# A change to a kernel

A Trainium2 kernel in Tile. Each change is traced through the code before it is run; then its result is given, and at the end why.

## The inputs

From the reference program:

~~~python
D_MODEL = 1024
BATCH = 1
SEQ = 1024
DEPTH = 2
EPS = 1e-6
ROPE_THETA = 10000.0
MASK_VALUE = -1e30
DN_HEADS = 4
DN_DK = 128
DN_DV = 128
DN_CONV = 4
DN_CHUNK = 64
SC_CHANNELS = 512
SC_CONV = 3
HG_HEADS = 4
HG_DK = 128
HG_DV = 128
HG_CHUNK = 64
SWA_PATTERNS = ((128, 1), (512, 4), (2048, 16))
SWA_HEADS = 4
SWA_DH = 128
FFN_HIDDEN = -(-8 * D_MODEL // (3 * 256)) * 256
DN_W = DN_HEADS * DN_DK
DN_VW = DN_HEADS * DN_DV
AB_SPLITS = (2 * DN_W + DN_VW, DN_VW, DN_HEADS, DN_HEADS, SC_CHANNELS, SC_CHANNELS, SC_CHANNELS)
AB_IN = sum(AB_SPLITS)
AB_OUT = DN_VW + SC_CHANNELS
HG_W = HG_HEADS * HG_DK
HG_VW = HG_HEADS * HG_DV
SWA_W = len(SWA_PATTERNS) * SWA_HEADS * SWA_DH
CD_SPLITS = (HG_W, HG_W, HG_VW, HG_VW, SWA_W, SWA_W, SWA_W)
CD_IN = sum(CD_SPLITS)
CD_OUT = HG_VW + SWA_HEADS * SWA_DH
N_EVEN = (DEPTH + 1) // 2
N_ODD = DEPTH // 2
kernel_name = 'hybrid_deltanet_shortconv_hgrn2_dilated_swa'
_drawn_inputs = setup_inputs
def setup_inputs(seed: int = 0) -> dict:
    key = jax.random.key(seed)
    keys = iter(jax.random.split(key, 24))
    f32 = jnp.float32
    def dense(shape, fan_in):
        return jax.random.normal(next(keys), shape, f32) * (fan_in ** -0.5)
    def gain(shape):
        return 1.0 + 0.02 * jax.random.normal(next(keys), shape, f32)
    x = jax.random.normal(next(keys), (BATCH, SEQ, D_MODEL), f32)
    norm_mix_g = gain((DEPTH, D_MODEL))
    norm_ffn_g = gain((DEPTH, D_MODEL))
    norm_final_g = gain((D_MODEL,))
    ab_w_in = dense((N_EVEN, D_MODEL, AB_IN), D_MODEL)
    dn_conv_w = dense((N_EVEN, DN_CONV, 2 * DN_W + DN_VW), DN_CONV)
    dn_a_log = jnp.log(jax.random.uniform(next(keys), (N_EVEN, DN_HEADS), f32, 1.0, 16.0))
    dt = jnp.exp(jax.random.uniform(next(keys), (N_EVEN, DN_HEADS), f32, math.log(1e-3), math.log(1e-1)))
    dn_dt_bias = dt + jnp.log(-jnp.expm1(-dt))
    dn_norm_g = gain((N_EVEN, DN_DV))
    sc_conv_w = dense((N_EVEN, SC_CONV, SC_CHANNELS), SC_CONV)
    ab_w_out = dense((N_EVEN, AB_OUT, D_MODEL), AB_OUT)
    cd_w_in = dense((N_ODD, D_MODEL, CD_IN), D_MODEL)
    hg_lower_bounds = 0.1 * jax.random.normal(next(keys), (N_ODD, HG_W), f32)
    hg_norm_g = gain((N_ODD, HG_DV))
    cd_w_out = dense((N_ODD, CD_OUT, D_MODEL), CD_OUT)
    ffn_w_gate = dense((DEPTH, D_MODEL, FFN_HIDDEN), D_MODEL)
    ffn_w_up = dense((DEPTH, D_MODEL, FFN_HIDDEN), D_MODEL)
    ffn_w_down = dense((DEPTH, FFN_HIDDEN, D_MODEL), FFN_HIDDEN)
    return {'x': x, 'norm_mix_g': norm_mix_g, 'norm_ffn_g': norm_ffn_g, 'norm_final_g': norm_final_g,
            'ab_w_in': ab_w_in, 'dn_conv_w': dn_conv_w, 'dn_a_log': dn_a_log, 'dn_dt_bias': dn_dt_bias,
            'dn_norm_g': dn_norm_g, 'sc_conv_w': sc_conv_w, 'ab_w_out': ab_w_out,
            'cd_w_in': cd_w_in, 'hg_lower_bounds': hg_lower_bounds, 'hg_norm_g': hg_norm_g,
            'cd_w_out': cd_w_out, 'ffn_w_gate': ffn_w_gate, 'ffn_w_up': ffn_w_up, 'ffn_w_down': ffn_w_down}
def setup_inputs(seed=0):
    import zlib
    import numpy as np
    out = dict(_drawn_inputs(seed))
    spreads = {}
    factors = {'norm_ffn_g': 3.262, 'norm_final_g': 2.998, 'dn_norm_g': 7.178, 'hg_norm_g': 8.0}
    for name, (base, spread) in spreads.items():
        noise = np.random.default_rng([zlib.crc32(name.encode()), seed]).standard_normal(out[name].shape)
        drawn = base * np.exp(spread * noise) if base else spread * noise
        out[name] = jnp.asarray(drawn.astype(out[name].dtype))
    for name, factor in factors.items():
        out[name] = (out[name] * factor).astype(out[name].dtype)
    return out
~~~

## The kernel

This version passes the check below. Parts that the changes do not touch are left out, as marked.

~~~python
from contextlib import ExitStack
import numpy as np
import concourse.bass as bass
import concourse.tile as tile
from concourse import mybir
from concourse._compat import with_exitstack
F32 = mybir.dt.float32
F32R = mybir.dt.float32r
I32 = mybir.dt.int32
AF = mybir.ActivationFunctionType
ALU = mybir.AluOpType
PSUM = bass.MemoryType.PSUM
# ... lines 13 to 17 left out
KT = DM // P
NH = 2
HT = 512
# ... lines 21 to 24 left out
KH = KT // 2
# ... lines 26 to 29 left out
R_MIX, R_FFN, R_FIN, R_CONV, R_SC, R_DNG, R_HGG, R_LB, R_ADT, R_END = 0, 16, 32, 40, 88, 100, 101, 102, 106, 114
# ... lines 31 to 41 left out
def hybrid_trunk_kernel(ctx: ExitStack, tc: tile.TileContext, x_t, w_all, w_down, w_ba, vecs, c_f, c_i, c_rope, out):
    nc = tc.nc
    V, S, G, T = nc.vector, nc.scalar, nc.gpsimd, nc.tensor
# ... lines 45 to 53 left out
    ring = ctx.enter_context(pool("ring", side="right"))
# ... lines 55 to 80 left out
        return ring.tile([P, 2, DM], F32R, tag="w", name="w", bufs=4)
# ... lines 82 to 85 left out
            raw = ring.tile([P, DM], F32, tag="raw", name="raw", bufs=2)
# ... lines 87 to 106 left out
    def hk(hn, z, k):
        return hn[k // KH][z][:, k % KH, :]
    def proj(w, hn, order=range(KT), o=None, first=True, last=True, late=False):
# ... lines 110 to 112 left out
    def quarter(pool_=None, name="hn"):
        p, n = (hnp, 8) if pool_ is None else (pool_, 6)
        return tuple(p.tile([P, KH, HT], F32R, tag="hn", name=name + "hl"[z], bufs=n) for z in range(2))
    hd = [[dr.tile([P, KT, HT], F32, name=f"hd{j}{i}") for i in range(NH)] for j in range(3)]
    cat = [[dr.tile([KT, P, HT], F32, name=f"cat{i}{j}") for j in range(NH)] for i in range(2)]
    class Trunk:
# ... lines 119 to 126 left out
        def begin(self, half, src, ds=range(KT)):
            self.h[half] = [self.hp.tile([P, KH, HT], F32, tag=f"h{half}{i}", name=f"h{half}{i}", bufs=1)
# ... lines 129 to 133 left out
        def at(self, half, d):
            return self.h[half][d // KH][:, d % KH, :]
# ... lines 136 to 150 left out
        def sums(self, half, cols=ALL, ahead=0):
# ... lines 152 to 187 left out
        def spread(self, r):
            n = r.shape[1]
            pb = psm()[:, 0:n * P]
            for j in range(n):
                T.transpose(pb[:, j * P:(j + 1) * P], r[:, j:j + 1].to_broadcast([P, P]), ident)
            return pb
        def save(self, half, d, dst):
            dma(dst[:, d, :], self.at(half, d))
        def scale(self, half, row, pb, ks=range(KT)):
            for k in ks:
                h = self.at(half, k)
                V.scalar_tensor_tensor(h, h, vec[:, row + k:row + k + 1], pb, op0=MULT, op1=MULT)
        def norm(self, half, row, dg=None):
            pb = self.spread(self.rms(half) if dg is None else dg)
            hn = [quarter(), quarter()]
            for k in range(KT):
                self.scale(half, row, pb, (k,))
# ... lines 205 to 209 left out
    def norm_first(tr, row, dg):
        pb = tr.spread(dg)
        b11, b21 = quarter(), quarter()
        for i, q in enumerate((b11, b21)):
            for k in (0, 2):
                tr.scale(0, row, pb, range(i * KH + k, i * KH + k + 2))
                splits(q, tr.h[0][i], ((k, k + 2),))
        return b11, b21
    class Up:
        def __init__(self, layer, left):
# ... lines 220 to 225 left out
            self.x, self.y, self.z, self.u2, self.g1, self.c22 = {}, {}, {}, {}, {}, {}
# ... lines 227 to 230 left out
        def raw(self, kind, f, spare=False):
            t = self.left.tile([P, DM], F32, tag="spare", name="raw", bufs=1) if spare else \
                ring.tile([P, DM], F32, tag="raw", name="raw", bufs=2)
            dma(t, self.source(kind, f))
            return t
# ... lines 236 to 248 left out
        def named(self, f, u, left, right):
            v = u.rearrange("p z (k c) -> p z k c", k=KT)
            for i, n in enumerate((left, right)):
                if n:
                    self.units[f][n] = tuple(v[:, z, i * KH:(i + 1) * KH] for z in range(2))
# ... lines 254 to 269 left out
        def prod(self, o, f, name, b, first=True, last=True, ks=range(KH), late=False):
# ... lines 271 to 298 left out
        def p6(self, f, t2):
            self.prod(self.x[f], f, "s2", t2, first=False)
            s = self.u2[f] = self.kept(f < 3, "u2")
# ... lines 302 to 317 left out
        def end12(self, f, b22):
# ... lines 319 to 322 left out
            V.tensor_tensor(h, self.u2.pop(f), z, op=ADD)
# ... lines 324 to 370 left out
        def run(self, tr, row, b11, b21, hx, close, left, right):
            E = mybir.EngineType
            with tc.manual_schedule(engines={E.PE, E.DVE, E.Activation, E.Pool}):
                b22, t3, t4 = self.turn(tr, row, b11, b21, hx, close, left, right)
# ... lines 375 to 426 left out
        def last_pair(self, b11, b21, b22, t1, t2, t3, t4, hx):
# ... lines 428 to 430 left out
                return self.left.tile([P, DM], F32, tag="spare", name="raw", bufs=1)
# ... lines 432 to 434 left out
                return ring.tile([P, DM], F32, tag="raw", name="raw", bufs=2)
# ... lines 436 to 439 left out
            def operand(p=None):
                raw, n = raws.pop(0)
                q = (p or hnp).tile([P, KH, HT], F32R, tag="hn", name="hidq", bufs=6 if p else 8)
# ... lines 443 to 496 left out
        def turn(self, tr, row, b11, b21, hx, close, left, right):
            def sub(eng, dst, x, y):
                eng.tensor_tensor(dst, x, y, op=SUB)
            xa = hx.tile([P, 2, DM], F32, tag="hn", name="xa", bufs=6)
            xu = hx.tile([P, 2, DM], F32R, tag="hn", name="xu", bufs=6)
            for i, kind in enumerate("gu"):
                dma(xa[:, i, :], self.source(kind, 1))
            ga, sa = xa[:, 0, :], xa[:, 1, :]
            w2 = self.raw("g", 2, True)
            u0, g0 = (ring.tile([P, DM], F32, tag="raw", name="raw", bufs=2) for _ in range(2))
            dma(g0, self.source("g", 0))
            dma(u0, self.source("u", 0))
            V.tensor_tensor(sa[:, HT:], sa[:, :HT], sa[:, HT:], op=ADD)
            sub(V, sa[:, :HT], sa[:, HT:], ga[:, :HT])
            split(xu[:, 0, :], xu[:, 1, :], sa)
            self.named(1, xu, "s2", "s1")
            self.part_a(0, g0)
            self.part_a(1, ga)
            self.part_a(2, w2)
            s = self.sums(g0, u0)
            sub(G, u0[:, :HT], g0[:, :HT], u0[:, :HT])
            sub(G, g0[:, HT:], g0[:, HT:], s[:, :HT])
            low = self.prepared(0, s, "s2", "s1")
            self.p1(0, b11)
            low()
# ... lines 522 to 526 left out
            pb = tr.spread(dg)
# ... lines 528 to 533 left out
            (a0, b0), (a1, b1) = tr.h[0], tr.h[1]
# ... lines 535 to 538 left out
            def comb(t, dst, x, y, between=lambda: None):
                for c in (lo, hi):
                    sub(V, dst[:, c, :], x[:, c, :], y[:, c, :])
# ... lines 542 to 547 left out
            def rest(t, src):
                for c in (lo, hi):
                    sub(V, t[1][:, c, :], src[:, c, :], t[0][:, c, :].bitcast(F32))
            tr.scale(1, row, pb, (0,))
            g = [self.snap(0)]
            low = self.prepared(0, u0, "s3", "a22")
            s = self.left.tile([P, DM], F32, tag="s", name="ws", bufs=1)
            sub(G, s[:, HT:], ga[:, HT:], sa[:, :HT])
            tr.scale(1, row, pb, (1, 2, 3))
            comb(t1, a0, a1, a0)
            low()
            u1 = self.raw("u", 1)
            tr.scale(1, row, pb, range(KH, KT))
            low = self.prepared(0, g0, None, "s4")
            low()
            u2 = self.raw("u", 2)
            sub(G, u1[:, :HT], ga[:, :HT], u1[:, :HT])
            rest(t1, a0)
# ... lines 566 to 568 left out
            comb(t2, a0, b1, a0)
            rest(t2, a0)
# ... lines 571 to 573 left out
            V.tensor_tensor(sa[:, HT:], u2[:, :HT], u2[:, HT:], op=ADD)
            sub(V, sa[:, :HT], sa[:, HT:], w2[:, :HT])
            low = self.prepared(2, sa, "s2", "s1")
            sub(G, w2[:, HT:], w2[:, HT:], sa[:, :HT])
            sub(G, u2[:, :HT], w2[:, :HT], u2[:, :HT])
            self.p6(0, t2)
            comb(t3, a1, b1, a1, low)
            self.p6(1, t2)
            rest(t3, a1)
            self.p5(2, t1, psg())
            low = self.prepared(1, u1, "s3", "a22")
            self.p6(2, t2)
            comb(t4, b0, b0, a0, low)
            rest(t4, b0)
            rest(b22, b1)
# ... lines 589 to 602 left out
            low = self.prepared(1, s, None, "s4", us[0])
            low()
            low = self.prepared(2, u2, "s3", "a22", us[1])
            low()
            self.add11(2, g[2])
            self.part(2, w2, None, "s4")
            a, b = self.raw("g", 3), self.raw("u", 3)
            low = self.prepared(3, a, "a11", "a12")
            self.end(0, t4, b22)
            low()
# ... lines 613 to 617 left out
    class Local(Up):
        def __init__(self, left):
# ... lines 620 to 622 left out
            self.b12 = dr.tile([P, KH, HT], F32, name="b12")
            self.units = {f: {} for f in range(len(PAIRS) + 1)}
            self.x, self.y, self.z, self.u2, self.g1, self.c22 = {}, {}, {}, {}, {}, {}
# ... lines 626 to 648 left out
        def silu2(self, f, half, d, x):
            th = self.right.tile([P, HT], F32, tag="sw", name="th", bufs=2)
            S.activation(th, x, AF.Tanh, scale=0.5)
# ... lines 652 to 665 left out
        def decay(self, f, step):
# ... lines 667 to 679 left out
            elif step == 2:
                S.activation(x, x, AF.Exp, scale=-1.0)
            elif step == 3:
                y, c = self.scratch("dy"), self.right.tile([P, HT], F32, tag="c", name="c", bufs=2)
                self.decays[u] += [y, c]
                S.activation(c, x, AF.Ln, scale=self.lb[:, h:h + 1], bias=1.0)
                S.activation(y, x, AF.Ln, scale=1.0, bias=1.0)
            else:
# ... lines 688 to 690 left out
                elif step == 5:
                    S.activation(y, y, AF.Exp, scale=-1.0)
# ... lines 693 to 759 left out
        def add12(self, f):
            h, z = self.u2.pop(f), self.z[f]
# ... lines 762 to 771 left out
        def run(self, tr, row, b11, b21, hx, close, left, right):
# ... lines 773 to 775 left out
            with tc.manual_schedule(engines=engines):
                b22, t3, t4 = self.turn(tr, row, b11, b21, hx, close, left, right)
# ... lines 778 to 798 left out
            n = f + 1
            self.p1(f, b11, True)
            self.copy22(f - 1)
            self.decay(f - 1, 2)
            self.decay(f - 1, 3)
            if not last:
                an = self.raw("g", n, n % 3 == 1)
            else:
                raws = [self.left.tile([P, DM], F32, tag="spare", name="raw", bufs=1),
                        ring.tile([P, DM], F32, tag="raw", name="raw", bufs=2)]
                for raw, j in zip(raws, (8, 9)):
                    dma(raw, w_all[W_AT["cd", j]])
            self.add22(f - 1)
            self.decay(f - 1, 4)
            self.part_b(f, self.s)
            self.sums_late(self.a, self.b, self.s)
            self.p2(f, b21, psm())
            g = self.snap(f)
            self.rope22(f - 1)
            self.decay(f - 1, 5)
            self.decay(f, 0)
            self.end21(f - 1, t4)
            self.add11(f)
            self.part_c(f, self.b)
            self.rope11(f)
            self.decay(f, 1)
            self.end12(f - 1, b22)
            self.p6(f, t2)
            self.rope21(f - 1)
            self.part_d(f, self.a)
            self.decay(f - 1, 6)
            if not last:
                bn = self.raw("u", n, n % 3 == 2)
            self.add12(f - 1)
            if not last:
                self.part_a(n, an)
            self.decay(f - 1, 7)
            self.store()
            self.p5(f, t1, psg())
            if last:
                self.lead_w = [unit(), unit()]
                split(self.lead_w[0][:, 0, :], self.lead_w[0][:, 1, :], raws[0])
                self.lead_raw = raws[1]
            self.rope12(f - 1)
            if not last:
                self.s = self.sums(an, bn)
                self.a, self.b = an, bn
            else:
                self.back = [ring.tile([P, DM], F32, tag="raw", name="raw", bufs=2) for _ in range(2)]
                for i, raw in enumerate(self.back):
                    dma(raw.rearrange("p (k t) -> p k t", k=2), self.b12[:, 2 * i:2 * i + 2, :])
            if f == 3:
                self.bounds()
            self.store()
            self.p7(f, t3)
        def early(self, hx):
            def sub(eng, dst, x, y):
                eng.tensor_tensor(dst, x, y, op=SUB)
            xa = hx.tile([P, 2, DM], F32, tag="hn", name="xa", bufs=6)
            xu = hx.tile([P, 2, DM], F32R, tag="hn", name="xu", bufs=6)
            u0, g0 = (ring.tile([P, DM], F32, tag="raw", name="raw", bufs=2) for _ in range(2))
            dma(g0, self.source("g", 0))
            for i, kind in enumerate("gu"):
                dma(xa[:, i, :], self.source(kind, 1))
            dma(u0, self.source("u", 0))
            w2 = self.raw("g", 2, True)
            ga, sa = xa[:, 0, :], xa[:, 1, :]
            self.part_a(0, g0)
            low1 = self.prepared(1, ga, "a11", "a12")
            V.tensor_tensor(sa[:, HT:], sa[:, :HT], sa[:, HT:], op=ADD)
            sub(V, sa[:, :HT], sa[:, HT:], ga[:, :HT])
            split(xu[:, 0, :], xu[:, 1, :], sa)
            self.named(1, xu, "s2", "s1")
            low2 = self.prepared(2, w2, "a11", "a12")
            s = self.sums(g0, u0)
            sub(G, u0[:, :HT], g0[:, :HT], u0[:, :HT])
            sub(G, g0[:, HT:], g0[:, HT:], s[:, :HT])
            low = self.prepared(0, s, "s2", "s1")
            self.begun = ga, sa, w2, u0, g0, (low1, low, low2)
        def turn(self, tr, row, b11, b21, hx, close, left, right):
# ... lines 879 to 894 stand in the diff
            self.p2(2, b21, psm())
            tr.short.close()
            self.snaps = left("snaps")
            (a0, b0), (a1, b1) = tr.h[0], tr.h[1]
            lo, hi = slice(0, 2), slice(2, 4)
            t1, b22 = quarter(name="t1"), quarter(name="b22")
            t2, t3, t4 = quarter(hx, "t2"), quarter(hx, "t3"), quarter(hx, "t4")
            self.t12 = t1, t2
            def comb(t, dst, x, y, between=lambda: None):
                for c in (lo, hi):
                    sub(V, dst[:, c, :], x[:, c, :], y[:, c, :])
                    high(t, dst, (c,))
                    if c is lo:
                        between()
            def high(t, src, cs=(lo, hi)):
                for c in cs:
                    S.copy(t[0][:, c, :], src[:, c, :])
            def rest(t, src):
                for c in (lo, hi):
                    sub(V, t[1][:, c, :], src[:, c, :], t[0][:, c, :].bitcast(F32))
            g = [self.snap(0)]
# ... lines 916 to 937 stand in the diff
            high(b22, b1)
# ... lines 939 to 949 stand in the diff
            self.p6(2, t2)
            comb(t4, b0, b0, a0, low)
            rest(t4, b0)
            rest(b22, b1)
            close()
            self.right = right("local")
            us = self.take()
            self.right.tile([P, 8], F32, name="pad")
            self.lb, self.omlb = (self.right.tile([P, 4], F32, name=n) for n in ("lb", "omlb"))
            self.lbe = self.right.tile([P, 8], F32, name="lbe")
            self.rmask = self.right.tile([P, HT], F32, name="rmask")
            self.table = self.right.tile([P, 2, T_LEN], F32, name="rope")
            dma(self.table, c_rope)
            dma(self.rmask, c_f[:, C_RM:C_END])
            self.p7(0, t3)
            self.copy22(0)
            self.add22(0)
# ... lines 967 to 972 stand in the diff
            self.add11(2)
            a = self.raw("g", 3)
            self.end21(0, t4)
            self.rope21(0)
            self.part(2, u2, "s3", "a22")
            b = self.raw("u", 3)
            self.end12(0, b22)
            self.add12(0)
            self.part(2, w2, None, "s4")
            self.end21(1, t4)
            self.rope21(1)
            self.part(3, a, "a11", "a12")
            self.end12(1, b22)
            self.add12(1)
            self.s = self.sums(a, b)
            while self.stores or self.adds:
                self.flush()
            self.p7(2, t3)
            self.a, self.b = a, b
            return b22, t3, t4
    def down(layer, up, tr, hx, hr, src, step, after):
        NK = NF // 2
        places = iter("hhxxxx" "hhhhxx" "hhxxxx" "hhhhxx" "hhxxxx" "xxhhhh")
        x = [up.bank, psm(), psm(), psm()]
        z = [psg(), psg(), psu(), psu()]
        def weights(src, n):
            w = unit()
            raw = ring.tile([P, DM], F32, tag="raw", name="raw", bufs=2)
            dma(raw[:, 0:n], src)
            split(w[:, 0, 0:n], w[:, 1, 0:n], raw[:, 0:n])
            return w
        def operand(src, i):
            n = min(2, NK - 2 * i)
            p, b = (hx, 6) if next(places) == "x" else (hnp, 8)
            q = p.tile([P, KH, HT], F32R, tag="hn", name="hidq", bufs=b)
            raw = hr.tile([P, 2, HT], F32, tag="hr", name="hr", bufs=2)
            dma(raw[:, 0:n], src[2 * i:2 * i + n].rearrange("f p t -> p f t"))
            split(q[:, 0:n, :], q[:, 2:2 + n, :], raw[:, 0:n])
            return q
        def add(half, d, o, cols=ALL, done=True):
            h = tr.at(half, d)[:, cols]
            with tc.high_priority(offset=100):
                V.tensor_tensor(h, h, o[:, cols], op=ADD)
            if done:
                after(half, d, cols)
        def last(part, d):
            a, b = slice(0, HT // 2), slice(HT // 2, HT)
            with tc.manual_schedule(engines={mybir.EngineType.PE, mybir.EngineType.DVE}):
                oa, ob = psu(), psm()
                part(oa, range(NK), a)
                add(1, d, oa, a)
                part(ob, range(3), b)
                parts = tr.sums(1, a)
                part(ob, range(3, 5), b)
                r = tr.inverse(*parts)
                part(ob, range(5, 8), b)
                pb = tr.spread(r)
                part(ob, range(8, NK), b)
                scaled(1, a, pb, ((0, 2),))
                add(1, d, ob, b)
                scaled(1, a, pb, ((2, 4), (4, 6)))
                r = tr.rms_direct(1, b)
                scaled(1, a, pb, ((6, 8),))
                scaled(1, b, tr.spread(r))
        def s1_done(q):
            if layer == 1 and q == 3:
                add(1, q, z[q], done=False)
        def s3_done(q):
            add(1, q + 4, x[q], done=False)
            add(1, q + 4, z[q])
        wd, sd = w_down[layer], up.sums_d
        b1, b2 = slice(0, NK), slice(NK, NF)
        products = (
            (wd[0, 0], up.hid[0, b1], x, True, lambda q: add(0, q, x[q], done=False)),
            (wd[0, 1], up.hid[0, b2], z, True, lambda q: add(0, q, z[q])),
            (sd[3], up.ts[0], z, True, s1_done),
            (sd[0], up.ts[1], x, False, lambda q: add(1, q, x[q], done=False)),
            (sd[2], up.ts[2], x, False, s3_done),
            (wd[1, 1], up.ts[3], x, False, lambda q: add(0, q + 4, x[q])),
            (sd[1], up.hid[1, b2], z, False, lambda q: add(1, q, z[q])))
        ops = {0: up.lead}
        for n, (w_src, _, banks, new, then) in enumerate(products):
# ... lines 1055 to 1062 left out
            for q in range(4):
# ... lines 1064 to 1083 left out
                if n < 4 and q % 2 == 0:
                    tr.load(n // 2, src[n // 2], range(n % 2 * KH + q, n % 2 * KH + q + 2))
# ... lines 1086 to 1091 left out
    def out_proj(name, cat_d, tr, src, order, half, hp, ahead=None):
        qs = {}
        for i, k in enumerate(order):
            if k // KH not in qs:
                qs[k // KH] = quarter()
# ... lines 1097 to 1111 left out
        if ahead:
            w = wload((name, 0), (name, 1))
            early = proj(wk(w, 0), qs, order[:KH], psu(), last=False)
# ... lines 1115 to 1117 left out
        for d0, n in ((0, 4), (4, 2), (6, 2)) if layer and not half else ((0, 2), (2, 2), (4, 2), (6, 2)):
# ... lines 1119 to 1127 left out
            for i, o in enumerate(os_):
                if early is not None:
                    o, early = proj(wk(now, 0), qs, order[KH:], early, first=False), None
# ... lines 1131 to 1136 left out
    def mixer_ab(hn, rb, hp, tr, first, later, second, close, wba, steps):
# ... lines 1138 to 1160 left out
        sums = psm()
# ... lines 1162 to 1183 left out
        ka, kb = range(KH), range(KH, KT)
# ... lines 1185 to 1200 left out
        os3.append(proj(wk(wvz, 0), hn[0], (0, 1), last=False))
        u, raw = later
# ... lines 1203 to 1205 left out
        proj(wk(wvz, 0), hn[0], (2,), os3[2], first=False, last=False)
        r = tr.inverse(*parts)
        proj(wk(wvz, 0), hn[0], (3, 4, 5), os3[2], first=False, last=False)
        pb = tr.spread(r)
        proj(wk(wvz, 0), hn[0], (6, 7), os3[2], first=False)
        second(0, (0, 1))
        S.copy(rb[0], pb)
# ... lines 1213 to 1224 left out
        proj(wk(wqk, 1), hn[1], range(1, KT), early[1, 1], first=False)
# ... lines 1226 to 1228 left out
        with ExitStack() as es:
# ... lines 1230 to 1237 left out
            def scalars():
                with ExitStack() as e2:
# ... lines 1240 to 1245 left out
                    S.activation(t1, t1, AF.Exp, scale=-1.0)
# ... lines 1247 to 1335 left out
            if True:
# ... lines 1337 to 1339 left out
                def conv_silu(h, which, w, half, carry, d):
# ... lines 1341 to 1346 left out
                    row = R_CONV + which * 4 + h
                    for j in range(4):
                        src = xp[:, j:j + HT]
                        wj = vec[:, row + 12 * j:row + 12 * j + 1]
# ... lines 1351 to 1355 left out
                    S.activation(th, a, AF.Tanh, scale=0.5)
# ... lines 1357 to 1492 left out
            def delta(yd, xd, load_al, load_cx):
# ... lines 1494 to 1566 left out
                def values(c):
# ... lines 1568 to 1571 left out
                    u2 = None
                    if c < 7:
                        u2 = bt("u2", bufs=1)
                        V.tensor_tensor(u2, v4(pu), hb(sca["cu"][:, c, :]), op=MULT)
                    u = bt("u", bufs=1)
                    S.copy(u, v4(pu))
                    uu[c] = u, u2
                def state(c):
                    cx, sp_, u2 = cxs[c], sts[c], uu[c][1]
                    p2 = psm()
                    for h in range(4):
                        T.matmul(p2[:, h * P:(h + 1) * P], cx[:, h, 0:P], u2[:, h, :], start=True, stop=True)
# ... lines 1584 to 1673 left out
    def mixer_cd(hn, hp, qkd, wv):
# ... lines 1675 to 1679 left out
        with ExitStack() as es:
# ... lines 1681 to 1686 left out
            def v_rows(w, tick, dst, tts=range(8)):
                v = [u.rearrange("p z (k e) -> p z k e", k=KH) for u in w]
                for tt in tts:
# ... lines 1690 to 1692 left out
                    mm3(o[:, 0:256], [(hk(hn[half], 0, k)[:, t], hk(hn[half], 1, k)[:, t], v[k // KH][:, 0, k % KH],
                                       v[k // KH][:, 1, k % KH]) for k in range(KT)])
# ... lines 1695 to 1712 left out
            def halves_of(w, half, tick):
                o = proj(w, hn[half], range(KH), last=False)
                tick(0.5)
                return proj(w, hn[half], range(KH, KT), o, first=False)
# ... lines 1717 to 1849 left out
            def hgrn_gates(tick):
                ws = [wload(("cd", 12 + 2 * i), ("cd", 13 + 2 * i)) for i in range(2)]
                for h in range(4):
                    for half in range(NH):
# ... lines 1854 to 1858 left out
                        S.activation(xg, halves_of(wk(ws[h // 2], h % 2), half, tick), AF.Tanh, scale=0.5)
# ... lines 1860 to 1909 left out
            class Attend:
# ... lines 1911 to 1921 left out
                def scores(self, n):
# ... lines 1923 to 1934 left out
                    for j, jj, m, z in self.blocks(n):
                        mk = swam if m == 2 else swam[:, P:]
                        nm = self.st[:, j, 0:1]
                        with tc.high_priority(offset=200):
                            V.tensor_tensor_reduce(s[:, z], o[:, z], mk, -SCALE, 3e38, ADD, MIN, nm)
                            S.activation(s[:, z], s[:, z], AF.Exp, scale=-1.0, bias=nm, accum_out=self.st[:, j, 1:2])
                def short_scores(self):
# ... lines 1942 to 1950 left out
                    for j in range(8):
                        z = slice(j * 64, (j + 1) * 64)
                        nm = self.st[:, j, 0:1]
                        with tc.high_priority(offset=200):
                            V.tensor_tensor_reduce(s[:, z], o[:, z], swam2, -SCALE, 3e38, ADD, MIN, nm)
                            S.activation(s[:, z], s[:, z], AF.Exp, scale=-1.0, bias=nm, accum_out=self.st[:, j, 1:2])
# ... lines 1957 to 2019 left out
            def combine(h, g, ol, sums):
# ... lines 2021 to 2033 left out
                S.activation(w3, w3, AF.Exp, scale=-1.0)
# ... lines 2035 to 2041 left out
                for p in range(1, 3):
                    for j in range(4):
                        x, w = t[p][:, j, 0:P], w3[:, p, j:j + 1]
                        S.activation(x, x, AF.Copy, scale=w)
# ... lines 2046 to 2128 left out
    tr = Trunk(es)
# ... lines 2130 to 2132 left out
    w0, w1 = ((unit(), ring.tile([P, DM], F32, tag="raw", name="raw", bufs=2)) for _ in range(2))
# ... lines 2134 to 2141 left out
    hn = [[quarter(), quarter()] for _ in range(NH)]
    rb = [hp.tile([P, HT], F32, name=f"rb{half}") for half in range(NH)]
    def scaled_in(half, d):
        x, g = tr.at(half, d), vec[:, R_MIX + d:R_MIX + d + 1]
        hi, lo = hk(hn[half], 0, d), hk(hn[half], 1, d)
        S.activation(hi, x, AF.Copy, scale=g)
        V.scalar_tensor_tensor(lo, x, g, hi.bitcast(F32), op0=MULT, op1=SUB)
    def second(step, ds=None, r=[]):
        if step < 2:
            for d in ds or range(KH * step, KH * step + KH):
# ... lines 2152 to 2161 left out
        u, raw = unit(), ring.tile([P, DM], F32, tag="raw", name="raw", bufs=2)
# ... lines 2163 to 2186 left out
        u, raw = w
# ... lines 2188 to 2197 left out
    ring.tile([P, 24], F32, name="pad")
# ... lines 2199 to 2209 left out
    def finish(half, dg):
        pb = tr.spread(dg)
        for k in range(KT):
            tr.scale(half, R_FIN, pb, (k,))
            if k % 2:
                dma(out[half, k - 1:k + 1].rearrange("k p t -> p k t"), tr.h[half][k // KH][:, k % KH - 1:k % KH + 1, :])
    def gain(half, d, cols=ALL):
        h = tr.at(half, d)[:, cols]
        S.activation(h, h, AF.Copy, scale=vec[:, R_FIN + d:R_FIN + d + 1])
    def scaled(half, cols, pb, ks=((0, 2), (2, 4), (4, 6), (6, 8))):
        for a, b in ks:
            h = tr.h[half][a // KH][:, a % KH:a % KH + b - a, cols]
            V.tensor_tensor(h, h, pb[:, None, :].to_broadcast([P, b - a, pb.shape[1]]), op=MULT)
            dma(out[half, a:b, :, cols].rearrange("k p t -> p k t"), h)
    for layer in range(2):
# ... lines 2225 to 2239 left out
        tr = Trunk(es)
        row = R_FFN + layer * KT
        if layer == 0:
            ahead[0] = tr
        for half in range(NH):
            steps = begun if half + layer == 0 else out_proj(("abo", "cdo")[layer], cat[layer][half], tr, residual[half],
                             ((4, 5, 6, 7, 0, 1, 2, 3), (0, 1, 2, 4, 5, 6, 3, 7))[layer], half, hp)
            for d, _ in enumerate(steps):
# ... lines 2248 to 2251 left out
                if half == 1 and d == 3:
                    b1 = norm_first(tr, row, dg)
        mes.close()
        hes = ExitStack()
        with ExitStack() as fes:
            hx = hes.enter_context(pool("hx"))
            up = Up(layer, fes.enter_context(pool("sums")))
            up.run(tr, row, *b1, hx, es.close, lambda n: fes.enter_context(pool(n)),
# ... lines 2260 to 2262 left out
        with ExitStack() as fes:
# ... lines 2264 to 2267 left out
            def after(half, d, cols):
                with tc.high_priority(offset=100):
                    tr.piece(half, d, cols=cols, n=(d + half * KH) % KT, alone=half == 1)
# ... lines 2271 to 2283 left out
        hn, residual = nxt, hd[1]
# ... lines 2285 to 2347 left out
~~~

## The check

Each version is built for the chip and then run in the instruction-level simulator with its race detector on. The run must end, and the outputs must be finite and agree with the reference within bounds. A version can fail by a data race, a semaphore race, a deadlock, NaN or inf, wrong values, a read of memory that it has not written, or a refusal by the build. The simulator fills memory that was never written with NaN and refuses most reads of bytes that still belong to an earlier tile. Tile gives a tile its slot at its first write; tiles of one tag take their slots in the order in which the code first writes them, while other ready work may be reordered; a deadlock over slots is found when the kernel is built.

## Change 1, to the kernel above

~~~diff
--- before.py
+++ after.py
@@ -879,16 +879,17 @@
             def sub(eng, dst, x, y):
                 eng.tensor_tensor(dst, x, y, op=SUB)
             ga, sa, w2, u0, g0, lows = self.begun
+            lows[0]()
+            lows[2]()
             self.p1(0, b11)
             parts = tr.sums(1)
             y = self.y[0] = psg()
             self.prod(y, 0, "a12", b21, last=False, ks=(0,))
             dg = tr.inverse(*parts)
-            lows[0]()
+            lows[1]()
             self.prod(y, 0, "a12", b21, first=False, ks=(1, 2, 3))
             pb = tr.spread(dg)
-            tr.scale(1, row, pb, (0,))
-            lows[2]()
+            tr.scale(1, row, pb, range(KH))
             self.p1(1, b11)
             self.p2(1, b21, psg())
             self.p1(2, b11)
@@ -916,22 +917,19 @@
             low = self.prepared(0, u0, "s3", "a22")
             s = self.left.tile([P, DM], F32, tag="s", name="ws", bufs=1)
             sub(G, s[:, HT:], ga[:, HT:], sa[:, :HT])
-            tr.scale(1, row, pb, (1, 2, 3))
             dma(self.b12, a1)
             comb(t1, a0, a1, a0)
-            lows[1]()
-            rest(t1, a0)
             low()
             u1 = self.raw("u", 1)
+            rest(t1, a0)
             tr.scale(1, row, pb, range(KH, KT))
             low = self.prepared(0, g0, None, "s4")
-            low()
-            u2 = self.raw("u", 2)
-            sub(G, u1[:, :HT], ga[:, :HT], u1[:, :HT])
             self.p5(0, t1, psm())
             self.p5(1, t1, psm())
             g.append(self.snap(1))
             comb(t2, a0, b1, a0)
+            low()
+            u2 = self.raw("u", 2)
             rest(t2, a0)
             self.add11(0)
             g.append(self.snap(2))
@@ -939,11 +937,10 @@
             V.tensor_tensor(sa[:, HT:], u2[:, :HT], u2[:, HT:], op=ADD)
             sub(V, sa[:, :HT], sa[:, HT:], w2[:, :HT])
             low = self.prepared(2, sa, "s2", "s1")
-            sub(G, w2[:, HT:], w2[:, HT:], sa[:, :HT])
-            sub(G, u2[:, :HT], w2[:, :HT], u2[:, :HT])
             self.p6(0, t2)
             comb(t3, a1, b1, a1, low)
             self.p6(1, t2)
+            sub(V, u1[:, :HT], ga[:, :HT], u1[:, :HT])
             rest(t3, a1)
             self.p5(2, t1, psg())
             low = self.prepared(1, u1, "s3", "a22")
@@ -967,6 +964,8 @@
             self.p7(1, t3)
             self.copy22(1)
             self.add22(1)
+            sub(V, w2[:, HT:], w2[:, HT:], sa[:, :HT])
+            sub(V, u2[:, :HT], w2[:, :HT], u2[:, :HT])
             self.add11(1)
             low = self.prepared(1, s, None, "s4", us)
             low()
~~~

### Trace

1. Hunks, in order.
 - Hunk 1 (`turn` of `Local`): `lows[0]()` and `lows[2]()` go ahead of `p1(0, b11)`. `lows[1]()` goes between the two `a12` products. The scale of half 1 covers k 0..3 at once. This touches units (ring tag "w"), `h[1]` and bank `pb`.
 - Hunk 2: the second scale call and the old `lows[1]()` go. `rest(t1, a0)` moves behind `u1 = self.raw("u", 1)`. The `s4` `low()` and the load of `u2` move behind `comb(t2, ...)`. The G subtraction into `u1` goes.
 - Hunk 3: the G subtractions into `w2` and `u2` go. The `u1` subtraction returns on V after `p6(1, t2)`.
 - Hunk 4: the `w2` and `u2` subtractions return on V after `add22(1)`. They read `sa`, which is in `xa` (pool `hx`, tag "hn", bufs=6).

2. Are the `lows` called before their sources exist? `early` builds `self.begun = ga, sa, w2, u0, g0, (low1, low, low2)`. All three closures therefore exist, and each is still called once. Index 0 is unit 1's `a11/a12`, index 2 is unit 2's, and index 1 is unit 0's `s2/s1`. Each call now comes no later than before relative to its product, so no product gains an unwritten low part.

3. Does the earlier `lows[1]()` harm tag "s"? The new `s`, named "ws", is first written by `sub(G, s[:, HT:], ga[:, HT:], sa[:, :HT])`. The old sums are now read before that line instead of after it. If both share the one slot, the release only comes earlier.

4. Scale of half 1: k 0..3 is `h[1][0]`, that is `a1`. `tr.scale(1, row, pb, range(KH))` precedes `dma(self.b12, a1)` and `comb(t1, a0, a1, a0)`, and k 4..7 still follow. Each k is scaled exactly once.

5. Ring tag "raw" has 2 slots, held by `u0` and `g0`. `u1` is loaded after the `low()` that reads `u0`. `u2` is loaded after the `low()` that reads `g0`, since both moved together. `u2` is first read in `V.tensor_tensor(sa[:, HT:], u2[:, :HT], u2[:, HT:], op=ADD)`, which still follows. No reader is left ahead of its load.

6. The `u1` subtraction on V: its consumer is `self.prepared(1, u1, "s3", "a22")`, two printed calls later. `ga` is not overwritten before that. Operands are fp32 SBUF, legal on VectorE.

7. The `w2`/`u2` subtractions: consumers are `self.part(2, u2, "s3", "a22")` and `self.part(2, w2, None, "s4")`, printed after the new place. The values have the right order. But how long does `sa` now live? Tag "hn" in `hx` gets, by first write:
 - `xa`, slot 1
 - `xu`, slot 2
 - `t2[0]`, `t2[1]`, slots 3 and 4
 - `t3[0]`, `t3[1]`, slots 5 and 6
 - `t4[0]`, `t4[1]`, a seventh and an eighth tile

 Each is 8 KiB per partition, and the pool has six slots.

8. Which tiles can give way? `t2` is kept by `self.t12` and read by later `self.p6(f, t2)`. `t3` is read by `p7(0, t3)` and again at `self.p7(2, t3)`, and is returned. So `t4` must take the slots of `xu` and `xa`. `xu` holds unit 1's `s2/s1`, whose printed products `p5(1, t1, ...)` and `p6(1, t2)` precede `comb(t4, ...)`, so `t4[0]` can take it through `S.copy`. `t4[1]` needs `xa`.

9. `t4[1]` is first written by `rest(t4, b0)`: `sub(V, t[1][:, c, :], ...)`. Formerly the last reads of `xa` (the `w2` subtraction, the `u1` subtraction and the low of `sa` handed to `comb(t3, ..., low)`) all stood above it. Now `sub(V, w2[:, HT:], w2[:, HT:], sa[:, :HT])` stands below it, after `p7(1, t3)` and `add22(1)`, on the same engine. `rest(t4, b0)` waits for the release of `xa`, and that release waits for an instruction queued behind `rest(t4, b0)`. VectorE's queue is strict FIFO by the Trainium skill's PSUM page.

10. Could the scheduler lift the later subtraction? `turn` runs inside `tc.manual_schedule(engines=engines)`, which keeps code order for the listed engines. The list in `Local.run` is left out; `Up.run` names `E.DVE`. If DVE is listed, the cycle has no way out. If it is not, the subtraction is ready work and could be hoisted. That is the one open point.

11. PSUM: the order of `psm()` and `psg()` calls is unchanged in every hunk.

12. Weighing: the only fault found is the lifetime of `xa` extended past the first write of `t4[1]`, with eight tiles on six slots and both ends on V. The forecast is a deadlock over slots, found at the build; the remaining chance of a pass rests on DVE being free to reorder there.

Verdict before the run: it deadlocks (chance of passing: 6 in 100).

### Result

The version deadlocked.

~~~text
DeadlockException: Deadlock detected!
Tile raw_9750 (needed by I-9751, InstDMACopy from kernel.py::234) is waiting for a slot of tag 'spare' of pool 'sums' (bufs=1); all of that tag's slots are held by raw_9298.
Tile t4l_9439 (needed by I-9578, InstTensorTensor from kernel.py::880) is waiting for a slot of tag 'hn' of pool 'hx' (bufs=6); all of that tag's slots are held by t2h_9434, t2l_9435, t3h_9436, t3l_9437, t4h_9438, xa_9290.
Tile raw_9659 (needed by I-9660, InstDMACopy from kernel.py::234) is waiting for a slot of tag 'raw' (without tag= or offset=, a tile's tag is its name) of pool 'ring' (bufs=2); all of that tag's slots are held by raw_9495, raw_9637.
If the tiles on a line above must be live at the same time, raise bufs= for their tag or give some of them another tag.
  line 2342, in kernel: with _tile.TileContext(nc) as tc:
~~~

## Trying a fix

Step 9 found it: in the message's second line `t4l_9439` is `t4[1]`, wanted by `I-9578` at line 880, and `xa_9290` holds the sixth slot. The `spare` and `raw` lines likely follow from it. The late `w2` subtraction must precede `rest(t4, b0)`; the `u2` one may stay.

~~~diff
--- before.py
+++ after.py
@@ -942,4 +942,5 @@
             self.p6(1, t2)
             sub(V, u1[:, :HT], ga[:, :HT], u1[:, :HT])
+            sub(V, w2[:, HT:], w2[:, HT:], sa[:, :HT])
             rest(t3, a1)
             self.p5(2, t1, psg())
@@ -965,5 +966,4 @@
             self.copy22(1)
             self.add22(1)
-            sub(V, w2[:, HT:], w2[:, HT:], sa[:, :HT])
             sub(V, u2[:, :HT], w2[:, :HT], u2[:, :HT])
             self.add11(1)
~~~

Every printed read of `xa` now stands above the first write of `t4[1]`, so its slot can be released. `w2` still gets its value after the subtraction into `sa` and before `self.part(2, w2, None, "s4")`, and the `u2` subtraction reads only the untouched half of `w2`. No tile is added. The remaining risk is a later wait over `raw`, `spare` or `w` that this deadlock hid, or a left-out read of `xa`; both seem unlikely. Chance of passing: 86 in 100.

The patched version passed the check.

The run confirms that all tiles find slots with the `w2` subtraction moved up; the patched version was not run on a chip. The patch cures the fault. It gives up the late place of that one subtraction, which now stands on V ahead of `rest(t3, a1)`; the late `u2` subtraction stays. That one move also ended the `spare` and `raw` waits, which bears out that they followed from the wait over `hn`. The hunks were not tested singly.

## Why change 1 failed

A slot is freed after the last access of its tile. When the tile that waits for the slot is first written on an engine kept in code order, that last access must not stand below the first write on the same engine, and on any engine it must not depend on work that waits for that write. The rule comes from how Tile gives and releases slots; that V keeps code order here likely rests on the manual schedule.

Before change 1 the `w2` subtraction ran on G, above `self.p6(0, t2)`, so the last printed read of `xa` stood ahead of the first write of `t4[1]`.

On a chip. The build stops while the instructions are being ordered, so no program exists and nothing reaches a chip.

The trace in hindsight. Steps 7 to 9 decided it, and they hold.

Step 1 is wrong to say of the `w2` and `u2` subtractions that both read `sa`: only the `w2` one does, while the `u2` one reads `w2` and `u2`.

Step 6 is off by one: "two printed calls later" is wrong, since `rest(t3, a1)` and `self.p5(2, t1, psg())` come between and `self.prepared(1, u1, "s3", "a22")` is the third call.

Step 10 rested on the left-out `engines` list. The failing build shows that the later subtraction was not lifted, and the pass of the patched version agrees with that, but neither prints the list. Step 3 rested on left-out lines for the tag of the sums. Step 8 rested on left-out lines for the readers of `xu`; the message, with `xu` absent from the holders, supports it.

To carry over. When a change moves the last access of a tile later in a manually scheduled block, list the first writes of that tag against its bufs and check that the access does not wait, through the order of its engine or through its operands, for the first write of the tile that must take the slot.
